# A change to a kernel

A Trainium2 kernel in raw Bass for eight cores. Each change is traced through the code before it is run; then its result is given, and at the end why.

## The inputs

From the reference program:

~~~python
D_MODEL = 1024
BATCH = 32
SEQ = 256
DEPTH = 1
DEC_BATCH = 4
DEC_SEQ = 1024
GRID_W = 64
CHUNK = 128
N_RET_HEADS = 4
RET_DK = D_MODEL // 8
RET_DV = D_MODEL // 4
RET_QK = N_RET_HEADS * RET_DK
RET_V = N_RET_HEADS * RET_DV
N_SG_GROUPS = 4
SG_WIDTH = D_MODEL
SG_GROUP = SG_WIDTH // N_SG_GROUPS
D_FF = ((8 * D_MODEL // 3 + 127) // 128) * 128
N_MOD = 9
ROPE_THETA = 10000.0
EPS = 1e-6
IN_SIZES = (RET_QK, RET_QK, RET_V, RET_V, SG_WIDTH, SG_WIDTH, 2 * D_MODEL)
IN_WIDTH = sum(IN_SIZES)
IN_SPLITS = tuple(int(s) for s in np.cumsum(IN_SIZES)[:-1])
def setup_inputs(seed: int = 0) -> dict:
    key = jax.random.key(seed)
    ks = jax.random.split(key, 24)
    nrm = lambda k, s, sc=1.0: jax.random.normal(k, s, jnp.float32) * sc
    D = D_MODEL
    base_logit = jnp.log(2.0 ** (5.0 + jnp.arange(N_RET_HEADS, dtype=jnp.float32)) - 1.0)
    return {
        "x_prompt": nrm(ks[0], (BATCH, SEQ, D)),
        "x_sample": nrm(ks[1], (DEC_BATCH, DEC_SEQ, D)),
        "state_ret_fwd": nrm(ks[2], (DEC_BATCH, DEPTH, N_RET_HEADS, RET_DK, RET_DV), 0.3),
        "state_ret_bwd": nrm(ks[3], (DEC_BATCH, DEPTH, N_RET_HEADS, RET_DK, RET_DV), 0.3),
        "c": nrm(ks[4], (DEC_BATCH, D)),
        "c_ctx": nrm(ks[5], (D,)),
        "w_ada": nrm(ks[6], (DEPTH, D, N_MOD * D), 0.3 * D ** -0.5),
        "b_ada": nrm(ks[7], (DEPTH, N_MOD * D), 0.1),
        "g_norm": 1.0 + nrm(ks[8], (DEPTH, 6, D), 0.1),
        "w_ffn1_in": nrm(ks[9], (DEPTH, D, 2 * D_FF), D ** -0.5),
        "w_ffn1_out": nrm(ks[10], (DEPTH, D_FF, D), D_FF ** -0.5),
        "w_in": nrm(ks[11], (DEPTH, D, IN_WIDTH), D ** -0.5),
        "ret_decay_logit": base_logit[None, None, :] + nrm(ks[12], (DEPTH, 2, N_RET_HEADS), 0.1),
        "g_ret": 1.0 + nrm(ks[13], (DEPTH, RET_V), 0.1),
        "w_ret_br": nrm(ks[14], (DEPTH, RET_V, D), RET_V ** -0.5),
        "g_sg": 1.0 + nrm(ks[15], (DEPTH, SG_WIDTH), 0.1),
        "b_sg": nrm(ks[16], (DEPTH, SG_WIDTH), 0.02),
        "w_sp": nrm(ks[17], (DEPTH, N_SG_GROUPS, CHUNK, CHUNK), CHUNK ** -0.5),
        "b_sp": 1.0 + nrm(ks[18], (DEPTH, N_SG_GROUPS, CHUNK), 0.1),
        "w_sg_br": nrm(ks[19], (DEPTH, SG_WIDTH, D), SG_WIDTH ** -0.5),
        "w_out": nrm(ks[20], (DEPTH, D, D), D ** -0.5),
        "w_ffn2_in": nrm(ks[21], (DEPTH, D, 2 * D_FF), D ** -0.5),
        "w_ffn2_out": nrm(ks[22], (DEPTH, D_FF, D), D_FF ** -0.5),
    }
~~~

## The kernel

This version passes the check below. Parts that the changes do not touch are left out, as marked.

~~~python
import numpy as np
from contextlib import ExitStack
import concourse.bass as bass
import concourse.mybir as mybir
from concourse.bass_utils import run_bass_kernel_spmd
F32 = mybir.dt.float32
BF16 = mybir.dt.bfloat16
AF = mybir.ActivationFunctionType
ALU = mybir.AluOpType
D = 1024
DFF = 2816
NTOK = 1536
EPS = 1e-6
NSLOT = 12
NJ = 22
# ... lines 16 to 21 left out
def slot_index():
    names = [("ada", r, q) for r in range(9) for q in range(4)]
    for L in (0, 2):
        names += [("w1", L, j) for j in range(NJ)]
        names += [("w2", L, s) for s in range(NJ // 2)]
    names += [("k", s) for s in range(2)] + [("q", s) for s in range(2)]
    for nm in ("v", "g", "vs"):
# ... lines 29 to 32 left out
    return {name: i for i, name in enumerate(names)}
class Marks:
# ... lines 35 to 41 left out
    def up(self, sem, *names, step=1):
        self.count[sem] = self.count.get(sem, 0) + step
        for name in names:
            self.value[name] = (sem, self.count[sem])
        return self.sems.get(sem), step
    def need(self, eng, *names):
        out = []
        for name in names:
            if name in self.value:
                sem, v = self.value[name]
                if v > self.passed.get((eng, sem), 0):
                    self.passed[(eng, sem)] = v
                    out.append((self.sems.get(sem), v))
        return out
# ... lines 56 to 58 left out
class Ring:
# ... lines 60 to 63 left out
    def restart(self):
        self.i = 0
        self.frees = {}
    def take(self, group, *frees):
        b = self.i % self.n
        self.i += 1
        before = self.frees.get(b, ())
        self.frees[b] = frees
        self.place[group] = b
        return b, before
    def take2(self, group, *frees):
# ... lines 75 to 77 left out
        before = self.frees.get(b, ()) + self.frees.get(b + 1, ())
        self.frees[b] = self.frees[b + 1] = frees
        self.place[group] = b
        return b, before
    def give(self, b, n, group, *frees):
        before = ()
        for i in range(b, b + n):
            before += self.frees.get(i, ())
            self.frees[i] = frees
# ... lines 87 to 100 left out
def chunks(G):
    return range(0, 8) if G == 0 else range(8, 12)
def tiles(G):
    return (0, 1) if G == 0 else (2,)
def order(on):
    on("setup")
    for c in range(4):
        on("sq", 0, c)
    on("ada0")
    on("pre", 0, 0)
    for c in range(4):
        on("pre", 0, c + 1)
        on("T", 0, c)
# ... lines 114 to 134 stand in the diff
            on("sq", 1, c - 2)
            on("pre", 1, c - 2)
        on("post", 0, c)
        if 3 <= c < 8:
            on("T", 1, c - 3)
    on("y3", 0, 0)
    on("T", 1, 5)
    on("sq", 1, 7)
    on("pre", 1, 7)
    on("y3", 0, 1)
    on("T", 1, 6)
    on("sq", 1, 8)
    on("pre", 1, 8)
    on("y3", 0, 2)
    on("post", 0, 9)
    on("T", 1, 7)
    on("y3", 0, 3)
    on("post", 0, 10)
    on("y3", 0, 4)
    on("K", 0, 7)
    on("post", 0, 11)
    on("sq", 1, 9)
    on("pre", 1, 9)
    on("T", 1, 8)
    on("K", 0, 6)
    on("UB", 7)
    on("sq", 1, 10)
    on("pre", 1, 10)
    on("T", 1, 9)
    on("K", 0, 5)
    on("UB", 6)
    on("sq", 1, 11)
    on("pre", 1, 11)
    on("T", 1, 10)
    on("K", 0, 4)
    on("UB", 5)
    on("T", 1, 11)
    for c in range(3, -1, -1):
        on("K", 0, c)
        on("UB", c + 1)
# ... lines 175 to 180 stand in the diff
            if first <= i - 2 <= last:
# ... lines 182 to 187 stand in the diff
                on("qd", G, i - 1)
            if first <= i - 3:
                on("rgT", G, i - 3)
            if first <= i - 2 <= last:
                on("norm", G, i - 2)
            if first <= i - 1 <= last:
                on("sc", G, i - 1)
            if i <= last:
                on("qa", G, i)
            if first <= i - 1 <= last:
# ... lines 198 to 209 stand in the diff
            on("sp", G, e, t)
        for e in range(8):
            for t in tiles(G):
                on("gates", G, e, t)
        if G == 0:
            for c in range(8):
                on("W", 0, c)
                if c >= 2:
                    on("sq", 2, c - 2)
                    on("pre", 2, c - 2)
                on("post", 1, c)
                if c >= 3:
                    on("T", 2, c - 3)
                if c % 2:
                    on("K", 1, 11 - c // 2)
                    if c > 1:
                        on("UB", 12 - c // 2)
            for c in (6, 7):
                on("sq", 2, c)
                on("pre", 2, c)
                on("T", 2, c - 1)
            on("UB", 8)
            on("T", 2, 7)
    for j in range(7):
        if j < 4:
            on("W", 1, 8 + j)
        if 2 <= j < 6:
            on("sq", 2, 6 + j)
            on("pre", 2, 6 + j)
        if j < 4:
            on("post", 1, 8 + j)
        on("hid", 2, j, 0)
        if j >= 3:
            on("T", 2, 5 + j)
        on("hid", 2, j, 1)
    for j in range(7):
        on("hid", 2, j, 2)
    for j in range(7, NJ):
        for t in range(3):
            on("hid", 2, j, t)
    for c in range(12):
        on("y", 2, c)
        on("post", 2, c)
    on("end")
def build_program():
# ... lines 255 to 258 left out
    x_in = dram("x_in", [NTOK, D])
# ... lines 260 to 264 left out
    s0_d = dram("s0", [2, 128, 1024])
# ... lines 266 to 268 left out
    st_out = dram("st_out", [3, 2, 2, 128, 1024], kind="ExternalOutput")
# ... lines 270 to 272 left out
    with es:
        def sb(name, shape, dt=F32):
            return es.enter_context(nc.sbuf_tensor("sb_" + name, shape, dt))
        U = sb("U", [128, 35840], BF16)
        Wt = [sb(f"W{i}", [128, 2048], BF16) for i in range(NSLOT)]
        hT = sb("hT", [128, 8, NTOK], BF16)
        xb = sb("xb", [128, 4, 1024])
        RA = sb("RA", [128, 1024])
        RB = sb("RB", [128, 1024])
        RG = sb("RG", [128, 1024])
        t1 = sb("t1", [128, 1024])
        xn = sb("xn", [128, 2, 1024], BF16)
        junk = sb("junk", [128, 1024], BF16)
        tmp3 = sb("tmp3", [128, 3, 512])
        SS = [sb("Sa", [128, 1024]), sb("Sb", [128, 1024])]
        Sfbf = sb("Sfbf", [128, 1024], BF16)
        MT = sb("MT", [128, 512])
        C = sb("C", [128, 8, 128])
        qdec = sb("qdec", [128, 2, 512], BF16)
        wspT = sb("wspT", [128, 4, 128], BF16)
        identB = sb("identB", [128, 128], BF16)
        cT32 = sb("cT32", [128, 8, 32], BF16)
# ... lines 295 to 303 left out
        xst = U[:, 11264:35840].bitcast(F32).rearrange("p (c d) -> p c d", d=1024)
        setf = U[:, 0:11264].bitcast(F32)
        small = setf[:, 0:NS]
        lgt = setf[:, 688:696]
        lg = setf[:, 696:704]
        karg = setf[:, 704:712]
        earg = setf[:, 720:1232]
        qe = setf[:, 1232:2256].rearrange("p (a e) -> p a e", e=512)
        bsp_b = setf[:, 2256:2768]
        wsp_n = U[:, 5536:6048].rearrange("p (g j) -> p g j", j=128)
# ... lines 314 to 321 stand in the diff
            return U[:, o:o + 1024]
        def Sb_(c):
            o = 8192 + c * 1024 if c < 8 else 20480 + (c - 8) * 1024
            return U[:, o:o + 1024]
        def k_(c):
            o = 24576 + (c if c < 8 else c - 8) * 512
            return U[:, o:o + 512]
# ... lines 329 to 335 left out
        rg = U[:, 30720:31744]
        kw = [U[:, 31744:32256], U[:, 32256:32768]]
        r_t = xn[:].rearrange("p a d -> p (a d)").bitcast(F32)
        sgl_ = [sgl, xb[:, 3, :]]
# ... lines 340 to 360 left out
        def ct_b(c_):
            if c_ == 7:
                return 0
            if c_ == 11:
                return 2
            return (1 if c_ < 8 else 2) if c_ % 2 else 0
# ... lines 367 to 372 left out
        def before_b(c_):
            return ("ld_s0b",) if c_ == 7 else ("Sf", 7) if c_ == 11 else ("Sb", c_ + 1)
        def before_f(c_):
            return ("ld_s0f",) if c_ == 0 else ("Sb", 8) if c_ == 8 else ("Sf", c_ - 1)
        def n_b(c_):
            return 7 - c_ if c_ < 8 else 27 - c_
# ... lines 379 to 391 stand in the diff
        slots = Slots()
        def pe_prog(pe):
            held = []
            def W(name):
                return Wt[slots.at(name) % NSLOT]
            def mm(out, lhsT, rhs, start, stop, *names):
# ... lines 398 to 400 left out
            def feat(group, b, before, wname, c0, rhs, ready, last, *names):
                for k in range(8):
# ... lines 403 to 405 left out
                    done = [slots.free(wname)] if last and k == 7 else []
                    mm(ps[:, b, :], w[:, k * 256 + c0:k * 256 + c0 + 128], rhs(k), k == 0, k == 7, *([group, *names] if k == 7 else []), *done)
            def toks(group, b, before, wname, cidx, last, inform):
                t_ = slice(cidx * 128, (cidx + 1) * 128)
                for k in range(8):
# ... lines 411 to 414 left out
                    names = [slots.free(nm)] if last and k % 4 == 3 else []
# ... lines 416 to 418 left out
            def toks2(group, wname, cidx, last, *frees, at=None):
                b, before = banks.take2(group, *frees) if at is None else banks.give(at, 2, group, *frees)
                for half in range(2):
                    toks(group, b + half, before, wname + (half,), cidx, last, half == 1)
            def setup():
# ... lines 424 to 428 left out
                for nm, row in (("RG", RG), ("RA", RA), ("RB", RB)):
                    b, before = banks.take2((nm + "_ps",), (nm + "0",))
                    for half in range(2):
                        for w in m.need("pe", ("ld_mod0",), ("onesf",), *before):
                            pe.wait_ge(*w)
                        mm(ps[:, b + half, :], onesf, row[0:1, half * 512:(half + 1) * 512], True, True, *([(nm + "_ps",)] if half else []))
                b, before = banks.take(("rs_ps",), ("C",))
# ... lines 436 to 438 left out
            def ada0():
                for r in (1, 0):
                    b, before = banks.take2(("mod_ps", r), ("mod_read", r))
                    for q in range(4):
                        nm = ("ada", r, q)
# ... lines 444 to 449 left out
            def ada(r):
                b, before = banks.take(("ada_ps", r), ("adar", r))
                for k in range(8):
                    for q in range(4):
                        nm = ("ada", r, q)
                        w = W(nm)
                        for x in m.need("pe", *before, ("w", nm), ("cT32",)):
# ... lines 457 to 460 left out
                        mm(ps[32 * q:32 * q + 32, b, 0:256], cT32[:, k, :], w[:, k * 256:(k + 1) * 256], k == 0, k == 7, *names)
            def T(L, cidx):
# ... lines 463 to 465 left out
                src = xn[:, (L * 12 + cidx) % 2, :]
                for k in range(8):
                    for w in m.need("pe", *before, ("xn", L, cidx), ("identB",)):
# ... lines 469 to 471 left out
            def hid(L, j, t):
# ... lines 473 to 476 left out
                b, before = banks.take(("b_ps", L, j, t), ("hid", L, j, t))
                feat(("b_ps", L, j, t), b, before, ("w1", L, j), 128, rhs, ready, t == 2)
            def y_mm(L, cidx, kk, half, b, before, last):
                nm = ("w2", L, kk // 2)
                w = W(nm)
                for x in m.need("pe", *before, ("w", nm), ("hid", L, 21, cidx // 4)):
                    pe.wait_ge(*x)
                names = [slots.free(nm)] if last and kk % 2 and half else []
                if kk == NJ - 1 and half:
                    names.append(("y_ps", L, cidx))
                o = (kk % 2) * 1024 + half * 512
                mm(ps[:, b + half, :], hidden[:, kk, cidx * 128:(cidx + 1) * 128], w[:, o:o + 512], kk == 0, kk == NJ - 1, *names)
            def y(L, cidx):
                b, before = banks.take2(("y_ps", L, cidx), ("y_read", L, cidx))
                for kk in range(NJ):
                    for half in range(2):
                        y_mm(L, cidx, kk, half, b, before, cidx == 11)
            def y3(L, part):
                if part == 0:
                    held[:] = [banks.take2(("y_ps", L, 9 + i), ("y_read", L, 9 + i)) for i in range(3)]
                for kk in range(8 * part, 8 * part + 8) if part < 2 else range(16, NJ):
                    for i in range(3) if part < 2 else (part - 2,):
                        for half in range(2):
                            y_mm(L, 9 + i, kk, half, *held[i], i == 2)
            def K(G, cidx):
                last = cidx == chunks(G)[0]
                group = ("k_ps", cidx)
                b, before = banks.give(banks.at(("T_ps", 1, 6)), 1, group, ("k_read", 7)) if cidx == 7 else banks.take(group, ("k_read", cidx))
                toks(("k_ps", cidx), b, before, ("k", G), cidx, last, True)
                toks2(("v_ps", cidx), ("v", G), cidx, last, ("v", cidx))
# ... lines 507 to 511 left out
            def UB(cidx):
                outer(("ub_ps", cidx), cidx, ("kbw", cidx), *banks.take2(("ub_ps", cidx), ("Sb", cidx)))
            def q(G, cidx):
                b, before = banks.give(7, 1, ("q_ps", cidx), ("q_read", cidx))
                toks(("q_ps", cidx), b, before, ("q", G), cidx, cidx == chunks(G)[-1], True)
# ... lines 517 to 536 left out
            def o(G, cidx):
                b, before = banks.give(0, 2, ("o_ps", cidx), ("normed", cidx))
                for h in range(4):
# ... lines 540 to 545 left out
                    for w in m.need("pe", ("qTd", cidx, 0), ("Sfbf", cidx)):
                        pe.wait_ge(*w)
                    mm(out, qTd[0][:, hs], Sfbf[:, ev], False, False)
                    for w in m.need("pe", ("qTd", cidx, 1), ("Sbbf", cidx)):
                        pe.wait_ge(*w)
                    mm(out, qTd[1][:, hs], Sb_(cidx)[:, ev], False, True, *([("o_ps", cidx)] if h == 3 else []))
            def rgT(G, cidx):
                b, before = banks.give(7, 1, ("rgT_ps", cidx), ("rgT", cidx))
                out = ps[:, b, :].bitcast(BF16)
                for e in range(8):
                    for w in m.need("pe", *before, ("rg", cidx)):
                        pe.wait_ge(*w)
                    ins = pe.transpose(out=out[:, e * 128:(e + 1) * 128], in_=rg[:, e * 128:(e + 1) * 128], identity=identB[:])
                ins.then_inc(*m.up("pe_sum", ("rgT_ps", cidx)))
            def vs(G, cidx):
                toks2(("vs_ps", cidx), ("vs", G), cidx, cidx == chunks(G)[-1], ("gvs", cidx), at={0: 2, 1: 4, 8: 2, 9: 4}.get(cidx))
            def u(G, e, t):
                last = t == tiles(G)[-1]
                b, before = banks.take(("u_ps", e, t), ("u", e, t))
                feat(("u_ps", e, t), b, before, ("u", G, e // 2), (e % 2) * 128, lambda k: hT[:, k, t * 512:(t + 1) * 512], [("hT", 1, 4 * t + 3)], last and e % 2 == 1)
            def sp(G, e, t):
                b, before = banks.take(("sp_ps", e, t), ("sp_read", e, t))
                for i, cidx in enumerate(range(4 * t, 4 * t + 4)):
                    for w in m.need("pe", *before, ("vn", cidx), ("wspT",)):
                        pe.wait_ge(*w)
                    mm(ps[:, b, i * 128:(i + 1) * 128], vn_(cidx)[:, e * 128:(e + 1) * 128], wspT[:, e // 2, :], True, True, *([("sp_ps", e, t)] if i == 3 else []))
            def gates(G, e, t):
                last = t == tiles(G)[-1]
# ... lines 574 to 578 left out
                feat(("gs_ps", e, t), b, before, ("gt", G, e), 128, hx, [], last)
# ... lines 580 to 582 left out
                feat(("sg_ps", e, t), b, before, ("br", G, e), 128, lambda k: su_[G][:, k, gt], [("su", 7, t)], last)
            def Wo(G, cidx):
                last = cidx == chunks(G)[-1]
                b, before = banks.take2(("y_ps", 1, cidx), ("y_read", 1, cidx))
                for kk in range(8):
                    nm = ("wo", G, kk // 2)
                    for half in range(2):
# ... lines 590 to 592 left out
                        names = [slots.free(nm)] if last and kk % 2 and half else []
# ... lines 594 to 597 left out
            steps = {"setup": setup, "ada0": ada0, "ada": ada, "T": T, "hid": hid, "y": y, "y3": y3, "K": K, "UB": UB, "q": q, "g": g, "kq": kq, "uf": uf, "sc": sc, "o": o, "rgT": rgT, "vs": vs, "u": u, "sp": sp, "gates": gates, "W": Wo}
            def on(name, *args):
                slots.stage += 1
                if name in steps:
                    steps[name](*args)
            slots.stage = 0
            order(on)
        def act_prog(a):
            junk_by = [("wspT",)]
            def setup():
# ... lines 608 to 611 left out
                a.activation(out=cT32[:].rearrange("p k (r s) -> p k r s", s=2), in_=c2.unsqueeze(2).to_broadcast([128, 8, 16, 2]), func=AF.Silu).then_inc(*m.up("act_tile", ("cT32",)))
# ... lines 613 to 615 left out
                for nm, row in (("RG", RG), ("RB", RB)):
                    for w in m.need("act", (nm + "_ps",)):
                        a.wait_ge(*w)
                    a.activation(out=two(row[:]), in_=pair(banks.at((nm + "_ps",))), func=AF.Copy).then_inc(*m.up("act_tile", (nm + "0",)))
# ... lines 620 to 637 left out
            def sq(L, cidx):
                n = L * 12 + cidx
                x = xst[:, cidx, :] if L == 0 else xb[:, (n - 12) % 4, :]
                for w in m.need("act", ("ld_xst", cidx) if L == 0 else ("x", L - 1, cidx), junk_by[0]):
# ... lines 642 to 644 left out
            def T(L, cidx):
                t = cidx // 4
                frees = [("b_ps", 0, 21, t)] if L == 1 else [("gs_ps", 7, t)] if L == 2 else []
                for w in m.need("act", ("T_ps", L, cidx), *frees):
# ... lines 649 to 651 left out
            def post(L, cidx):
# ... lines 653 to 658 left out
            def hid(L, j, t):
                i, before = tring.take(("gate", L, j, t), ("hid", L, j, t))
# ... lines 661 to 663 left out
            def K(G, cidx):
                frees = [("y_ps", 0, 11)] if G == 0 else [("ret_ps", 7, 1)]
                for w in m.need("act", ("v_ps", cidx), *frees):
                    a.wait_ge(*w)
                a.activation(out=two(v_(cidx)), in_=pair(banks.at(("v_ps", cidx))), func=AF.Copy).then_inc(*m.up("act_tile", ("v", cidx)))
            def store(n):
                done, where = (("Sb", 7 - n), (0, 1)) if n < 8 else (("Sf", n - 8), (0, 0)) if n < 16 else (("Sb", 27 - n), (0, 1)) if n < 20 else (("Sf", n - 12), (0, 0))
# ... lines 671 to 677 stand in the diff
                    store(n - 1)
                for w in m.need("act", before_b(cidx), ("cc",), ("y_ps", 0, 11) if cidx < 8 else ("ret_ps", 7, 1)):
                    a.wait_ge(*w)
                a.activation(out=Sb_(cidx), in_=S_in(n), func=AF.Identity, scale=cc[:, ct:ct + 1]).then_inc(*m.up("act_tile", ("Sbbf", cidx)))
            def kq(G, cidx):
                for w in m.need("act", ("kq_ps", cidx), *([("sc_ps", cidx - 1), ("qTd", cidx - 1, 1)] if cidx else [("y_ps", 0, 11)])):
                    a.wait_ge(*w)
                a.activation(out=kqT, in_=ps[:, banks.at(("kq_ps", cidx)), :].bitcast(BF16), func=AF.Copy).then_inc(*m.up("act_tile", ("kqT", cidx)))
            def uf(G, cidx):
# ... lines 687 to 689 left out
                frees = [("o_ps", cidx - 1)] if cidx else []
                for w in m.need("act", before_f(cidx), *frees):
                    a.wait_ge(*w)
                a.activation(out=Sfbf[:], in_=S_in(n), func=AF.Identity, scale=cc[:, ct:ct + 1]).then_inc(*m.up("act_tile", ("Sfbf", cidx)))
            def norm(G, cidx):
                b = banks.at(("o_ps", cidx))
                for h in range(4):
                    oo = ps[:, b + h // 2, (h % 2) * 256:(h % 2) * 256 + 256]
                    for w in m.need("act", ("onorm", cidx), ("rg", cidx - 1) if cidx % 8 else ("T_ps", 2, 7) if cidx else ("T_ps", 1, 11)):
# ... lines 699 to 706 left out
            def g(G, cidx):
                free = {0: ("y_ps", 0, 11), 1: ("st_x", 11), 8: ("vn", 6), 9: ("st_x", 19)}.get(cidx, ("rg", cidx - 2))
                for w in m.need("act", ("g_ps", cidx), free, ("xn", 1, 11) if G == 0 else ("xn", 2, 7)):
                    a.wait_ge(*w)
                a.activation(out=two(sgl_[cidx % 2]), in_=pair(banks.at(("g_ps", cidx))), func=AF.Silu).then_inc(*m.up("act_tile", ("sgl", cidx)))
            def vs(G, cidx):
                first, last = chunks(G)[0], chunks(G)[-1]
                if cidx == first + 1:
                    store(n_f(last))
                free = ("vn", cidx - 2) if cidx - 2 >= first else ("rg", last - 1 + cidx % 2)
# ... lines 717 to 730 left out
            steps = {"setup": setup, "sq": sq, "T": T, "post": post, "hid": hid, "K": K, "UB": UB, "rgT": rgT, "kq": kq, "uf": uf, "norm": norm, "g": g, "vs": vs, "u": u, "gates": gates}
            order(lambda name, *x: steps[name](*x) if name in steps else None)
        def dve_prog(v):
            t1_by = [("C",)]
            def setup():
# ... lines 736 to 744 left out
                v.scalar_tensor_tensor(out=two(RA[:]), in0=pair(banks.at(("RA_ps",))), scalar=1.0, in1=two(RG[:]), op0=ALU.add, op1=ALU.mult).then_inc(*m.up("dve_tile", ("RA0",)))
# ... lines 746 to 771 left out
                v.tensor_tensor(out=MT[:].rearrange("p (h i) -> p h i", i=128), in0=earg.rearrange("p (h i) -> p h i", i=128), in1=c(O_ID, 128).unsqueeze(1).to_broadcast([128, 4, 128]), op=ALU.add).then_inc(*m.up("dve_tile", ("MT0",)))
                for w in m.need("dve", ("MT0",)):
                    v.wait_ge(*w)
                v.tensor_scalar(out=MT[:], in0=MT[:], scalar1=128.0 ** -0.5, scalar2=0.0, op0=ALU.mult, op1=ALU.add).then_inc(*m.up("dve_tile", ("MT",)))
                for w in m.need("dve", ("qe",)):
                    v.wait_ge(*w)
                for a in range(2):
                    ins = v.tensor_scalar(out=qdec[:, a, :], in0=qe[:, a, :], scalar1=128.0 ** -0.5, scalar2=0.0, op0=ALU.mult, op1=ALU.add)
                ins.then_inc(*m.up("dve_tile", ("qdec",)))
                rs = ps[:, banks.at(("rs_ps",)), :]
                for e in range(8):
# ... lines 783 to 785 left out
                    ins = v.scalar_tensor_tensor(out=C[:, e, :], in0=rs[:, gs], scalar=cols[:, 16 + e:17 + e], in1=bsp_b[:, gs], op0=ALU.mult, op1=ALU.add)
                ins.then_inc(*m.up("dve_tile", ("C",)))
            def ada0():
                for half in range(2):
# ... lines 790 to 792 left out
                    v.tensor_tensor(out=t1[:, hs], in0=RG[:, hs], in1=ps[:, banks.at(("mod_ps", 1)) + half, :], op=ALU.mult).then_inc(*m.up("dve_tile", ("gmod", half), *([("mod_read", 1)] if half else [])))
                    for w in m.need("dve", ("gmod", half)):
                        v.wait_ge(*w)
                    v.tensor_tensor(out=RA[:, hs], in0=RA[:, hs], in1=t1[:, hs], op=ALU.add).then_inc(*m.up("dve_tile", ("RA", 0, 0)))
                for half in range(2):
# ... lines 798 to 800 left out
                    v.tensor_tensor(out=RB[:, hs], in0=RB[:, hs], in1=ps[:, banks.at(("mod_ps", 0)) + half, :], op=ALU.add).then_inc(*m.up("dve_tile", *([("RB", 0, 0), ("mod_read", 0)] if half else [])))
                t1_by[0] = ("RA", 0, 0)
            def ada(r):
                i = r // 3
                dst = SS[1][:, (r % 4) * 256:(r % 4) * 256 + 256]
                src = ps[:, banks.at(("ada_ps", r)), 0:256]
                kind = r % 3
                frees = [("st_row", r - 4)] if r >= 4 else []
                for w in m.need("dve", ("ada_ps", r), ("ld_quad",), *frees):
# ... lines 810 to 817 left out
            def pre(L, cidx):
                n = L * 12 + cidx
                x = xst[:, cidx, :] if L == 0 else xb[:, (n - 12) % 4, :]
                for w in m.need("dve", ("pre_rstd", L, cidx), ("RA", L, cidx // 8), ("RB", L, cidx // 8), t1_by[0]):
                    v.wait_ge(*w)
                v.scalar_tensor_tensor(out=t1[:], in0=x, scalar=rst[:, n:n + 1], in1=RA_(L, cidx)[:], op0=ALU.mult, op1=ALU.mult).then_inc(*m.up("dve_tile", ("xa", L, cidx)))
                prev = [("T_ps",) + divmod(n - 2, 12)] if n >= 2 else []
                if L == 2 and cidx in (0, 1, 8, 9):
                    prev.append(("vn", 7 if cidx < 2 else 11))
                for w in m.need("dve", ("xa", L, cidx), *prev):
                    v.wait_ge(*w)
                v.tensor_tensor(out=xn[:, n % 2, :], in0=t1[:], in1=RB_(L, cidx)[:], op=ALU.add).then_inc(*m.up("dve_tile", ("xn", L, cidx)))
                t1_by[0] = ("xn", L, cidx)
            def post(L, cidx):
                n = 36 + L * 12 + cidx
                x = xb[:, (n - 36) % 4, :]
                b = banks.at(("y_ps", L, cidx))
                for w in m.need("dve", ("post_rstd", L, cidx), ("RG", L, cidx // 8), t1_by[0]):
                    v.wait_ge(*w)
                v.scalar_tensor_tensor(out=two(t1[:]), in0=pair(b), scalar=rst[:, n:n + 1], in1=two(RG[:]), op0=ALU.mult, op1=ALU.mult).then_inc(*m.up("dve_tile", ("y_read", L, cidx)))
                for w in m.need("dve", ("y_read", L, cidx), ("ld_x", L, cidx)):
                    v.wait_ge(*w)
                v.tensor_tensor(out=x, in0=x, in1=t1[:], op=ALU.add).then_inc(*m.up("dve_tile", ("x", L, cidx)))
                t1_by[0] = ("x", L, cidx)
# ... lines 842 to 848 stand in the diff
                    v.wait_ge(*w)
                v.tensor_tensor(out=hidden[:, j, t * 512:(t + 1) * 512], in0=tmp3[:, i, :], in1=ps[:, banks.at(("b_ps", L, j, t)), :], op=ALU.mult).then_inc(*m.up("dve_tile", ("hid", L, j, t)))
            def rope_mul(src, cidx, ready, done):
                xv = src.rearrange("p (h d) -> p h d", d=128)
                x8 = src.rearrange("p (h d) -> p h d", d=64)
                for w in m.need("dve", ready, ("ld_rope",), t1_by[0]):
# ... lines 855 to 858 left out
            def rope_add(dst, cidx, ready, done, *frees):
# ... lines 860 to 862 left out
                for w in m.need("dve", ready, *frees):
# ... lines 864 to 867 left out
            def K(G, cidx):
                src = ps[:, banks.at(("k_ps", cidx)), :]
                if G == 0:
                    rope_mul(src, cidx, ("k_ps", cidx), ("k_read", cidx))
                    rope_add(k_(cidx), cidx, ("k_read", cidx), ("k", cidx), ("y_ps", 0, 11))
                else:
                    for w in m.need("dve", ("k_ps", cidx), ("uf_ps", 7), ("kq_ps", 7)):
                        v.wait_ge(*w)
                    v.tensor_copy(out=k_(cidx), in_=src).then_inc(*m.up("dve_tile", ("k", cidx), ("k_read", cidx)))
                for w in m.need("dve", ("k", cidx), ("kd",), ("ub_ps", cidx + 2) if cidx < 6 or cidx in (8, 9) else ("uf_ps", 7) if G else ("y_ps", 0, 11)):
                    v.wait_ge(*w)
                v.tensor_tensor(out=kw[cidx % 2].rearrange("p (h d) -> p h d", d=128), in0=k_(cidx).rearrange("p (h d) -> p h d", d=128), in1=kd[:, 4:8].unsqueeze(2).to_broadcast([128, 4, 128]), op=ALU.mult).then_inc(*m.up("dve_tile", ("kbw", cidx)))
            def state(psn, cidx, n, ct, d, prev, cast, done, *frees):
                b = banks.at((psn, cidx))
                for h in range(4):
                    col = 8 + ct * 8 + d * 4 + h
                    hv = slice(h * 256, (h + 1) * 256)
                    for w in m.need("dve", (psn, cidx), ("cc",), prev, cast, *frees):
                        v.wait_ge(*w)
                    ins = v.scalar_tensor_tensor(out=S_out(n)[:, hv], in0=S_in(n)[:, hv], scalar=cc[:, col:col + 1], in1=ps[:, b + h // 2, (h % 2) * 256:(h % 2) * 256 + 256], op0=ALU.mult, op1=ALU.add)
# ... lines 888 to 895 stand in the diff
                state("uf_ps", cidx, n, ct_f(cidx), 0, before_f(cidx), ("Sfbf", cidx), ("Sf", cidx), *S_free(n), *other)
            def q(G, cidx):
                src = ps[:, banks.at(("q_ps", cidx)), :]
                if G == 0:
                    rope_mul(src, cidx, ("q_ps", cidx), ("q_read", cidx))
                else:
# ... lines 902 to 904 left out
            def qa(G, cidx):
                if G == 0:
                    rope_add(qrot_(cidx), cidx, ("q_read", cidx), ("qrot", cidx), *([("kq_ps", cidx - 1)] if cidx else [("y_ps", 0, 11)]))
            def qd(G, cidx):
                for w in m.need("dve", ("kqT", cidx), ("qdec",), *([("o_ps", cidx - 1)] if cidx else [])):
                    v.wait_ge(*w)
                v.tensor_tensor(out=qTd[0], in0=qT, in1=qdec[:, 0, :], op=ALU.mult).then_inc(*m.up("dve_tile", ("qTd", cidx, 0)))
            def o(G, cidx):
# ... lines 913 to 915 left out
                for h in range(4):
                    for w in m.need("dve", ("o_ps", cidx), *([("ovar", cidx - 2)] if cidx >= 2 else []), *([("vn", 6 + i)] if G else [])):
# ... lines 918 to 930 left out
            def rg_(G, cidx):
                for w in m.need("dve", ("normed", cidx), ("sgl", cidx), *([("rgT_ps", cidx - 1)] if cidx else [("y_ps", 0, 11)])):
                    v.wait_ge(*w)
                v.tensor_tensor(out=rg, in0=r_t, in1=sgl_[cidx % 2], op=ALU.mult).then_inc(*m.up("dve_tile", ("rg", cidx)))
            def sc(G, cidx):
                for w in m.need("dve", ("sc_ps", cidx), ("MT",), *([("o_ps", cidx - 1)] if cidx else [])):
                    v.wait_ge(*w)
                v.tensor_tensor(out=Pm, in0=ps[:, banks.at(("sc_ps", cidx)), :], in1=MT[:], op=ALU.mult).then_inc(*m.up("dve_tile", ("Pm", cidx)))
            def vs(G, cidx):
# ... lines 940 to 942 left out
                for h in range(2):
                    for w in m.need("dve", ("gvs", cidx), ("vn", cidx - 2) if cidx - 2 >= chunks(G)[0] else ("ovar", chunks(G)[-1] - 1 + i)):
# ... lines 945 to 950 left out
                for w in m.need("dve", ("vmv", cidx), ("normed", chunks(G)[-1] - 1 + i)):
                    v.wait_ge(*w)
                v.tensor_scalar(out=rn[:, i, 0:1], in0=mv[:, i, 1:2], scalar1=EPS, scalar2=0.0, op0=ALU.add, op1=ALU.add).then_inc(*m.up("dve_tile", ("vvar", cidx)))
            def vn(G, cidx):
# ... lines 955 to 958 left out
                v.tensor_scalar(out=vn_(cidx), in0=src, scalar1=mv[:, i, 0:1], scalar2=rn[:, i, 0:1], op0=ALU.subtract, op1=ALU.mult).then_inc(*m.up("dve_tile", ("vn", cidx)))
            def sp(G, e, t):
                nt = len(tiles(G))
# ... lines 962 to 966 left out
                for w in m.need("dve", ("sp_ps", e, t), ("cols",), ("C",), ("su",) + prev if prev[0] >= 0 else t1_by[0]):
                    v.wait_ge(*w)
                v.scalar_tensor_tensor(out=half.rearrange("p (a q) -> p a q", q=128), in0=src, scalar=cols[:, 8 + e:9 + e], in1=C[:, e:e + 1, :].to_broadcast([128, 4, 128]), op0=ALU.mult, op1=ALU.add).then_inc(*m.up("dve_tile", ("sp_read", e, t)))
# ... lines 970 to 985 left out
            steps = {"setup": setup, "ada0": ada0, "ada": ada, "pre": pre, "post": post, "hid": hid, "K": K, "UB": UB, "q": q, "qa": qa, "qd": qd, "uf": uf, "sc": sc, "o": o, "rg": rg_, "vs": vs, "vn": vn, "sp": sp, "gates": gates}
            order(lambda name, *a: steps[name](*a) if name in steps else None)
        def pool_prog(g):
# ... lines 989 to 991 left out
            def setup():
                g.dma_start(out=wsp_n, in_=w_sp.rearrange("g i j -> i g j")).then_inc(*m.up("ld_wsp", ("ld_wsp",), step=16))
            def weights():
                while at["load"] < len(names):
# ... lines 996 to 1002 left out
                    key = name if name[0] in ("ada", "w1", "w2") else name[:1] + name[2:]
                    g.dma_start(out=Wt[i % NSLOT][:], in_=w_all[WIDX[key]]).then_inc(*m.up(f"w{i % NSLOT}", ("w", name), step=16))
# ... lines 1005 to 1013 left out
            def sq(L, cidx):
                rstd(L * 12 + cidx, ("pre_ssq", L, cidx), ("pre_rstd", L, cidx))
            def post(L, cidx):
# ... lines 1017 to 1025 left out
            def vs(G, cidx):
# ... lines 1027 to 1030 left out
            def q(G, cidx):
                frees = [("ub_ps", cidx)] if cidx - 2 < chunks(G)[0] else [("uf_ps", cidx - 2)]
                for w in m.need("pool", ("k", cidx), ("kd",), *frees):
                    g.wait_ge(*w)
                g.tensor_tensor(out=kw[cidx % 2].rearrange("p (h d) -> p h d", d=128), in0=k_(cidx).rearrange("p (h d) -> p h d", d=128), in1=kd[:, 0:4].unsqueeze(2).to_broadcast([128, 4, 128]), op=ALU.mult).then_inc(*m.up("pool_tile", ("kfw", cidx)))
            def kq(G, cidx):
                for w in m.need("pool", ("kqT", cidx), ("qdec",), *([("o_ps", cidx - 1)] if cidx else [])):
                    g.wait_ge(*w)
                g.tensor_tensor(out=qTd[1], in0=qT, in1=qdec[:, 1, :], op=ALU.mult).then_inc(*m.up("pool_tile", ("qTd", cidx, 1)))
# ... lines 1040 to 1045 left out
            def sp(G, e, t):
                if e >= 6 and t == tiles(G)[0]:
                    gain(G, e - 6)
            def gates(G, e, t):
                if e < 6 and t == tiles(G)[0]:
                    gain(G, e + 2)
            steps = {"setup": setup, "sq": sq, "post": post, "norm": norm, "vs": vs, "q": q, "kq": kq, "sp": sp, "gates": gates}
            def on(name, *args):
                at["stage"] += 1
                if name in steps:
                    steps[name](*args)
# ... lines 1057 to 1062 stand in the diff
                s.dma_start(out=RA[0:1, :], in_=mod0_d[1]).then_inc(*m.up("ld_mod0", step=16))
                s.dma_start(out=RG[0:1, :], in_=mod0_d[2]).then_inc(*m.up("ld_mod0", ("ld_mod0",), step=16))
                s.dma_start(out=small[:, O_ID:O_A], in_=small_d[:, O_ID:O_A]).then_inc(*m.up("ld_id", ("ld_id",), step=16))
# ... lines 1066 to 1081 stand in the diff
                s.dma_start(out=dst[:], in_=rows_s[r, sl:sl + 1, :].partition_broadcast(128)).then_inc(*m.up("ld_" + nm, done, step=16))
# ... lines 1083 to 1089 stand in the diff
            def ada(r):
                for w in m.need("sp", ("adar", r)):
                    s.wait_ge(*w)
                for q in range(4):
# ... lines 1094 to 1121 stand in the diff
                for w in m.need("sp", ("x", L, cidx)):
                    s.wait_ge(*w)
# ... lines 1124 to 1132 stand in the diff
                    for w in m.need("sp", ("hid", 0, 21, 2)):
                        s.wait_ge(*w)
                    s.dma_start(out=rope_t, in_=rope_d).then_inc(*m.up("ld_rope", ("ld_rope",), step=16))
# ... lines 1136 to 1142 stand in the diff
        m.sems = {name: es.enter_context(nc.semaphore(name)) for name in sorted(m.count)}
        m.restart()
        banks.restart()
        tring.restart()
        block = es.enter_context(nc.Block())
        block.tensor(pe_prog)
        block.scalar(act_prog)
# ... lines 1150 to 1167 left out
def kernel(x_prompt, x_sample, state_ret_fwd, state_ret_bwd, c, c_ctx, w_ada, b_ada, g_norm,
# ... lines 1169 to 1189 left out
    base_small[:, O_GRET:O_GRET + 8] = f(g_ret)[0].reshape(8, 128).T
    base_small[:, O_GSG:O_GSG + 8] = f(g_sg)[0].reshape(8, 128).T
    base_small[:, O_BSG:O_BSG + 8] = f(b_sg)[0].reshape(8, 128).T
# ... lines 1193 to 1205 left out
    col0 = {"q": 0, "k": 512, "v": 1024, "g": 2048, "u": 3072, "vs": 4096}
    for name, i in widx.items():
        kind, dst = name[0], w_all[i]
        if kind == "ada":
            o = name[1] * D + name[2] * 256
            dst.reshape(128, 8, 256)[:] = ada_v[:, :, o:o + 256]
        elif kind == "w1":
# ... lines 1213 to 1215 left out
        elif kind == "w2":
            dst.reshape(128, 2, D)[:] = w2_v[name[1]][:, 2 * name[2]:2 * name[2] + 2]
        elif kind == "wo":
            dst.reshape(128, 2, D)[:] = wo_v[:, 2 * name[1]:2 * name[1] + 2]
        elif kind == "u":
            o = col0["u"] + name[1] * 256
            dst.reshape(128, 8, 256)[:] = in_v[:, :, o:o + 256]
        elif kind in ("br", "gt"):
# ... lines 1224 to 1234 left out
    for cid in range(8):
# ... lines 1236 to 1242 left out
        x_in = np.ascontiguousarray(np.concatenate([xa, x_prompt[pb_], x_prompt[pc_]], axis=0))
# ... lines 1244 to 1249 left out
        s0 = np.zeros((2, 128, 1024), np.float32)
        if smp is not None:
# ... lines 1252 to 1254 left out
            s0[0] = state_ret_fwd[smp, 0].transpose(1, 0, 2).reshape(128, 1024)
            s0[1] = state_ret_bwd[smp, 0].transpose(1, 0, 2).reshape(128, 1024)
        m = dict(shared)
        m.update({"x_in": x_in, "small": sm, "rope": rope, "s0": s0})
# ... lines 1259 to 1282 left out
~~~

## The check

Each version is built for the chip and then run in the instruction-level simulator with its race detector on. The run must end, and the outputs must be finite and agree with the reference within bounds. A version can fail by a data race, a semaphore race, a deadlock, NaN or inf, wrong values, a read of memory that it has not written, or a refusal by the build. The simulator fills memory that was never written with NaN and refuses most reads of bytes that still belong to an earlier tile. The race detector takes semaphore waits and drains, with what follows from them, as order. Queue order serves between TensorE's matmuls and transposes, except in the row-tile case below; on another engine it does not order a compute instruction's write after an earlier compute instruction's read, whatever the distance. It also counts as data races, when nothing orders them, two engines on one PSUM bank and 32-partition quadrant, reads included; two matmuls from different row tiles of one tiling mode into one bank and quadrant; and two Pool instructions in which different Q7 cores both read or both write the same 16 partitions, the cores being counted from each operand's start partition. A wait on an engine's compute instruction covers its earlier compute instructions. Most reads of SBUF or PSUM bytes last written under another tensor's name are refused, padding included.

## Change 1, to the kernel above

~~~diff
--- before.py
+++ after.py
@@ -114,21 +114,27 @@
         if c < 2:
             on("ada", c)
         on("sq", 0, c + 4)
-    for t in range(3):
-        for j in range(4):
-            c = 4 * t + 4 + j
-            if c + 1 < 12:
-                on("pre", 0, c + 1)
-            on("hid", 0, j, t)
-            if c < 12:
-                on("T", 0, c)
-            if c + 4 < 12:
-                on("sq", 0, c + 4)
-    for j in range(4, NJ):
+    for i, (j, t) in enumerate([(j, 0) for j in range(4)] + [(j, t) for j in range(8) for t in range(2) if j > 3 or t]):
+        if i < 3:
+            on("pre", 0, i + 5)
+        elif 11 <= i < 15:
+            on("pre", 0, i - 3)
+        on("hid", 0, j, t)
+        if i < 4:
+            on("T", 0, i + 4)
+        elif 12 <= i:
+            on("T", 0, i - 4)
+        if 7 <= i < 11:
+            on("sq", 0, i + 1)
+        if i == 11:
+            on("ada", 2)
+    for j in range(8):
+        on("hid", 0, j, 2)
+    for j in range(8, NJ):
         for t in range(3):
             on("hid", 0, j, t)
-        if j % 2 == 0 and j <= 16:
-            on("ada", j // 2)
+        if j % 2 == 0 and j <= 18:
+            on("ada", j // 2 - 1)
     for c in range(9):
         on("y", 0, c)
         if c >= 2:
@@ -175,6 +181,7 @@
     on("UB", 0)
     for G in range(2):
         first, last = chunks(G)[0], chunks(G)[-1]
+        blocks = [(e, t) for e in range(8) for t in tiles(G)]
         for i in range(first, last + 4):
             if i <= last:
                 on("q", G, i)
@@ -182,6 +189,9 @@
                 on("o", G, i - 2)
             if i == last + 2:
                 on("vs", G, first)
+            if i == last + 3:
+                on("vs", G, first + 1)
+                on("u", G, *blocks[0])
             if first <= i - 1 <= last:
                 on("kq", G, i - 1)
                 on("uf", G, i - 1)
@@ -198,12 +208,11 @@
                 on("g", G, i - 1)
             if first <= i - 2 <= last:
                 on("rg", G, i - 2)
-        for c in chunks(G)[1:]:
+        on("vn", G, first)
+        for c in chunks(G)[2:]:
             on("vs", G, c)
             on("vn", G, c - 1)
         on("vn", G, last)
-        blocks = [(e, t) for e in range(8) for t in tiles(G)]
-        on("u", G, *blocks[0])
         for i, (e, t) in enumerate(blocks):
             if i + 1 < len(blocks):
                 on("u", G, *blocks[i + 1])
@@ -314,8 +323,8 @@
         ones = U[:, 6048:6176]
         cT128 = U[:, 6176:7200].rearrange("p (k r) -> p k r", r=128)
         onesf = setf[0:1, 3600:3728]
-        RA_ = lambda L, c: RG if L == 0 and c >= 8 else RA
-        RB_ = lambda L, c: SS[0] if L == 0 and c >= 8 else RB
+        RA_ = lambda L, c: RA if L == 2 or c < 8 else SS[1] if L else RG
+        RB_ = lambda L, c: RB if L == 2 or c < 8 else SS[0]
         quad = xb[:].rearrange("p a d -> p (a d)")[:, 0:3840].rearrange("p (r e) -> p r e", e=256)
         def v_(c):
             o = c * 1024 if c < 8 else 16384 + (c - 8) * 1024
@@ -379,13 +388,11 @@
         def n_f(c_):
             return 8 + c_ if c_ < 8 else 12 + c_
         def S_out(n):
-            return SS[(n // 2) % 2]
+            return xb[:, 0, :] if n < 2 else SS[(n // 2) % 2][:]
         def S_in(n):
-            if n == 8:
-                return xb[:, 2, :]
-            return SS[(n // 2) % 2 if n % 2 or n == 0 else 1 - (n // 2) % 2][:]
+            return xb[:, 0, :] if n == 0 else xb[:, 2, :] if n == 8 else S_out(n if n % 2 else n - 1)
         def S_free(n):
-            return [("st_s", n - 3)] if n % 2 == 0 and n not in (0, 2) else []
+            return [("st_s", n - 3)] if n % 2 == 0 and n > 4 else [("xn", 1, 11)] if n in (2, 4) else []
         m = Marks()
         banks = Ring(8)
         tring = Ring(3)
@@ -671,7 +678,7 @@
                 cidx, d = done[1], where[1]
                 for w in m.need("act", done):
                     a.wait_ge(*w)
-                a.dma_start(out=st_out[cidx // 4, (cidx % 4) // 2, d], in_=S_out(n)[:]).then_inc(*m.up(f"st_s{(n // 2) % 2}", ("st_s", n), step=16))
+                a.dma_start(out=st_out[cidx // 4, (cidx % 4) // 2, d], in_=S_out(n)).then_inc(*m.up(f"st_s{(n // 2) % 2 if n > 1 else 2}", ("st_s", n), step=16))
             def UB(cidx):
                 ct, n = ct_b(cidx), n_b(cidx)
                 if n % 2 == 0 and n not in (0, 16):
@@ -842,7 +849,7 @@
             def hid(L, j, t):
                 i = tring.at(("gate", L, j, t))
                 if L == 0:
-                    frees = [("C",), ("qdec",), ("MT",), ("cT32",)] + ([("xn", 0, 11)] if j >= 4 else [])
+                    frees = [("C",), ("qdec",), ("MT",), ("cT32",)] + ([("xn", 0, 11)] if j >= 8 else [("xn", 0, 7)] if j == 7 else [])
                 else:
                     frees = [("ret_ps", 7, 2), ("sg_ps", 7, 2)] + ([("y_ps", 1, 11), ("vn", 11)] if j >= 6 else [])
                 for w in m.need("dve", ("b_ps", L, j, t), ("silu", L, j, t), *frees):
@@ -888,8 +895,7 @@
                 ins.then_inc(*m.up("dve_tile", done))
             def UB(cidx):
                 n = n_b(cidx)
-                other = [("st_row", r) for r in (5, 6, 7, 8)] if n == 2 else []
-                state("ub_ps", cidx, n, ct_b(cidx), 1, before_b(cidx), ("Sbbf", cidx), ("Sb", cidx), *S_free(n), *other)
+                state("ub_ps", cidx, n, ct_b(cidx), 1, before_b(cidx), ("Sbbf", cidx), ("Sb", cidx), *S_free(n))
             def uf(G, cidx):
                 n = n_f(cidx)
                 other = [("Sb", 0)] if n == 8 else []
@@ -1057,6 +1063,8 @@
                 weights()
             order(on)
         def sp_prog(s):
+            def load_xst(i):
+                s.dma_start(out=xst[:, i, :], in_=x_in[i * 128:(i + 1) * 128, :]).then_inc(*m.up(f"ld_xst{i}", ("ld_xst", i), step=16))
             def setup():
                 s.dma_start(out=small[:, O_P127:NS], in_=small_d[:, O_P127:NS]).then_inc(*m.up("ld_small", ("ld_small",), step=16))
                 s.dma_start(out=RB[0:1, :], in_=mod0_d[0]).then_inc(*m.up("ld_mod0", step=16))
@@ -1066,16 +1074,19 @@
                 s.dma_start(out=lgt, in_=rows_d[:, R_LG:R_LG + 8].partition_broadcast(128)).then_inc(*m.up("ld_lgt", ("ld_lgt",), step=16))
                 s.dma_start(out=small[:, O_A:O_P127], in_=small_d[:, O_A:O_P127]).then_inc(*m.up("ld_tab", ("ld_tab",), step=16))
                 s.dma_start(out=bsp_b, in_=rows_d[:, R_BSP:R_BSP + 512].partition_broadcast(128)).then_inc(*m.up("ld_bsp", ("ld_bsp",), step=16))
-                for i in range(4):
-                    s.dma_start(out=xst[:, i, :], in_=x_in[i * 128:(i + 1) * 128, :]).then_inc(*m.up(f"ld_xst{i}", ("ld_xst", i), step=16))
+                load_xst(0)
                 for w in m.need("sp", ("quad0",)):
                     s.wait_ge(*w)
                 for q in range(4):
                     s.dma_start(out=quad[32 * q:32 * q + 2].rearrange("p r e -> p (r e)"), in_=quad_d[q]).then_inc(*m.up("ld_quad", ("ld_quad",), step=16))
+                for w in m.need("sp", ("w", ("ada", 1, 3))):
+                    s.wait_ge(*w)
+                for i in range(1, 4):
+                    load_xst(i)
                 for w in m.need("sp", ("w", ("ada", 0, 2))):
                     s.wait_ge(*w)
                 for i in range(4, 8):
-                    s.dma_start(out=xst[:, i, :], in_=x_in[i * 128:(i + 1) * 128, :]).then_inc(*m.up(f"ld_xst{i}", ("ld_xst", i), step=16))
+                    load_xst(i)
             def row(dst, nm, r, sl, done, *frees):
                 for w in m.need("sp", ("st_row", r), *frees):
                     s.wait_ge(*w)
@@ -1083,7 +1094,7 @@
             def load_x(n):
                 L, cidx = divmod(n, 12)
                 src = x_in if L == 0 else xs
-                held = [("rg", 7)] if n == 15 else [("rg", 11)] if n == 23 else [("Sf", 0), ("Sfbf", 0)] if n == 14 else []
+                held = [("rg", 7)] if n == 15 else [("rg", 11)] if n == 23 else [("Sf", 0), ("Sfbf", 0)] if n == 14 else [("st_s", 1), ("Sb", 5), ("Sbbf", 5)] if n == 12 else []
                 for w in m.need("sp", *([("st_x", n - 12)] if L else [("adar", 8)]), *held, *([("st_x", n - 4), ("xn",) + divmod(n + 8, 12)] if n >= 4 else [])):
                     s.wait_ge(*w)
                 s.dma_start(out=xb[:, n % 4, :], in_=src[cidx * 128:(cidx + 1) * 128, :]).then_inc(*m.up(f"ld_x{n % 4}", ("ld_x", L, cidx), step=16))
@@ -1094,28 +1105,37 @@
                     s.dma_start(out=rows_s[r, :, q * 256:(q + 1) * 256], in_=SS[1][32 * q:32 * q + 2, (r % 4) * 256:(r % 4) * 256 + 256]).then_inc(*m.up(f"st_row{r}", ("st_row", r), step=16))
                 if r == 1:
                     for i in range(8, 12):
-                        s.dma_start(out=xst[:, i, :], in_=x_in[i * 128:(i + 1) * 128, :]).then_inc(*m.up(f"ld_xst{i}", ("ld_xst", i), step=16))
+                        load_xst(i)
                     row(SS[0], "s0", 0, 1, ("RB", 0, 1))
                     row(RG, "RG", 1, 1, ("RA", 0, 1), ("RA", 0, 0))
                 if r == 2:
                     row(RG, "RG", 2, 0, ("RG", 0, 0), ("xn", 0, 11))
-                    s.dma_start(out=SS[0][:], in_=s0_d[1]).then_inc(*m.up("ld_s0", ("ld_s0b",), step=16))
                 if r == 4:
                     row(RB, "RB", 3, 0, ("RB", 1, 0), ("xn", 0, 11))
                     row(RA, "RA", 4, 0, ("RA", 1, 0), ("xn", 0, 11))
                 if r == 8:
-                    for n in range(2):
+                    row(SS[0], "s0", 3, 1, ("RB", 1, 1), ("xn", 0, 11))
+                    row(SS[1], "s1", 4, 1, ("RA", 1, 1), *[("st_row", i) for i in (5, 6, 7, 8)])
+                    for n in range(3):
                         load_x(n)
             def pre(L, cidx):
-                if cidx == 7 and L:
-                    row(RB, "RB", 3 * L, 1, ("RB", L, 1), ("xn", L, 7))
-                    row(RA, "RA", 3 * L + 1, 1, ("RA", L, 1), ("xn", L, 7))
-                if cidx == 11 and L == 1:
-                    for w in m.need("sp", ("st_x", 10), ("xn", 1, 10)):
+                if (L, cidx) == (2, 7):
+                    row(RB, "RB", 6, 1, ("RB", 2, 1), ("xn", 2, 7))
+                    row(RA, "RA", 7, 1, ("RA", 2, 1), ("xn", 2, 7))
+                if L == 1 and cidx < 9:
+                    load_x(cidx + 3) if cidx + 3 < 12 else None
+                if L == 1 and cidx in (8, 10):
+                    for w in m.need("sp", ("st_x", cidx), ("xn", 1, cidx)):
                         s.wait_ge(*w)
-                    s.dma_start(out=xb[:, 2, :], in_=s0_d[0]).then_inc(*m.up("ld_s0", ("ld_s0f",), step=16))
+                    s.dma_start(out=xb[:, cidx - 8, :], in_=s0_d[1 if cidx == 8 else 0]).then_inc(*m.up("ld_s0", ("ld_s0b",) if cidx == 8 else ("ld_s0f",), step=16))
+            def K(G, cidx):
+                if cidx == 0:
                     row(RB, "RB", 6, 0, ("RB", 2, 0), ("xn", 1, 11))
                     row(RA, "RA", 7, 0, ("RA", 2, 0), ("xn", 1, 11))
+                    row(RG, "RG", 5, 0, ("RG", 1, 0), ("x", 0, 11))
+            def qa(G, cidx):
+                if cidx in (4, 5):
+                    load_x(8 + cidx)
             def post(L, cidx):
                 n = L * 12 + cidx
                 dst = y_out if L == 2 else xs
@@ -1124,9 +1144,9 @@
                 s.dma_start(out=dst[cidx * 128:(cidx + 1) * 128, :], in_=xb[:, n % 4, :]).then_inc(*m.up(f"st_x{n % 4}", ("st_x", n), step=16))
                 if cidx == 7:
                     row(RG, "RG", 3 * L + 2, 1, ("RG", L, 1))
-                if cidx == 11 and L < 2:
-                    row(RG, "RG", 3 * L + 5, 0, ("RG", L + 1, 0))
-                if n + 2 < 36:
+                if (L, cidx) == (1, 11):
+                    row(RG, "RG", 8, 0, ("RG", 2, 0))
+                if L and n + 2 < 36:
                     load_x(n + 2)
             def y(L, cidx):
                 if L == 0 and cidx == 0:
@@ -1136,7 +1156,7 @@
             def end():
                 for w in m.need("sp", ("st_s", 21), ("st_s", 23), *[("st_x", n) for n in range(32, 36)]):
                     s.wait_ge(*w)
-            steps = {"setup": setup, "ada": ada, "pre": pre, "post": post, "y": y, "end": end}
+            steps = {"setup": setup, "ada": ada, "pre": pre, "post": post, "K": K, "qa": qa, "y": y, "end": end}
             order(lambda name, *a: steps[name](*a) if name in steps else None)
         for prog in (pe_prog, act_prog, dve_prog, pool_prog, sp_prog):
             prog(Dry())
~~~

### Trace

1. Hunks, in order.
 - `order`, hid: layer 0 `hid` runs j 0–7 for t 0 and 1, then t 2; `ada(2)` at i=11, `ada(3..8)` at even j 8–18. Touches `Wt` slots, `hidden`, `xn`, `hT`.
 - `order`, G loop: `vs(first+1)` and the first `u` move to i=last+3, before `rgT(last)`. Touches PSUM banks and rn/mv.
 - `RA_`, `RB_`: layer 1, c>=8 read `SS[1]`, `SS[0]`.
 - `S_out/S_in/S_free`: n=0,1 live in `xb[:, 0, :]`; n=2,4 wait `("xn", 1, 11)`.
 - `store`: n=1 uses a new semaphore `st_s2`.
 - DVE `hid` frees: j 4–6 wait on no xst, j=7 on `xn 0,7`.
 - DVE `UB`: the st_row waits go.
 - SP: `load_xst` order with a wait on `("ada",1,3)`; `load_x` moved to `ada(8)`, `pre(1,·)` and `qa(4,5)`; `held` for n=12; rows and s0 loads moved; `K` and `qa` steps added.

2. First hunk, indices. The list gives i=0–3 (0..3,0), 4–7 (0..3,1), 8 (4,0), 9 (4,1), 10 (5,0), 11 (5,1), 12–15 (6,0),(6,1),(7,0),(7,1). `pre` makes 5,6,7 at i=0–2 and 8–11 at i=11–14; `T` makes 4–7 at i=0–3 and 8–11 at i=12–15; `sq` makes 8–11 at i=7–10. Each occurs once. `hid(0,1)` at i=4 follows T 7; t=2 follows T 11. `pre(0,10)` at i=13 waits T_ps 8, made at i=12; `pre(0,11)` at i=14 waits T_ps 9, made at i=13. No circle appears.

3. Do held weights exceed 12 slots? w1 is freed only at t=2, so w1 0–7 stay. By first use the order is ada 1 and 0 (8 names), w1 0–3 (8–11), w1 4,5 (12,13), ada 2 (14–17), w1 6,7 (18,19). Index 19 needs index 7 freed, an ada 0 name. Index 20 (w1 8) needs index 8 (w1 0), freed at `hid(0,2)`, which is issued before `hid(8,0)`. Live at most: 8 + 4 = 12, exactly enough. The Pool loader's gate is left out; the indices allow progress.

4. Does `hidden` now overwrite something live? Taking `hidden` as 22 rows of 1536 from the start of U (its definition is left out, 22×1536=33792 fits), j=4 covers 6144..7680, j=6 ends at 10752, and xst starts at 11264. j=4 hits `cT128` 6176..7200, `ones` and `onesf` to 7456. `ones` feeds rs_ps, read before `("C",)`. `cT128` feeds mod_ps, whose result DVE consumes in `ada0` before any `hid`. `onesf` feeds the row broadcasts, consumed for RA0 and RB0 before that too. j=7 is 10752..12288, overlapping xst chunk 0 (11264..13312); `("xn",0,7)` on DVE follows the xa and rstd of chunk 0, so both ACT's square and DVE's read are finished. j>=8 keeps `xn 0,11`. Safe.

5. Does SP jam at `ada(2)`? `row(RG, ..., ("xn", 0, 11))` waits at i=11 for DVE's i=14. That needs xst 8–11, RG and SS[0] rows, all issued in SP's `ada(1)`. No later SP step is needed, so it clears.

6. SP setup: is the wait on `("w",("ada",1,3))` racing with the next load of slot 3? That load is index 15 and needs PE's release of (1,3) in `ada(1)`, behind `T(0,1)`, which needs xn 0,1, hence xst 1, issued after SP's wait. The wait is ordered before the next increments. Index 18, for the older wait on (0,2), keeps its number and is queued on Pool behind index 12, which needs `ada(1)` as well.

7. `SS[1]` as an RA row. `ada` writes it in quarters, and `st_row` DMAs read it. The row load lists `st_row` 5–8 and `row` adds st_row 4; writes of r>=4 waited on `st_row r-4`, so 0–3 are covered through them. `SS[0]` is loaded after `xn 0,11`, its last layer 0 read. The `ld_s1` name comes from `sorted(m.count)`.

8. Are loads sharing `ld_s0` ordered? RB(0,1)=16, RB(1,1)=32, s0b=48, s0f=64. RB(1,1) is issued after xn 0,11, past the RB(0,1) wait. s0b follows `xn 1,8`, past the RB(1,1) wait. s0f follows `xn 1,10`; in DVE order `UB(7)` precedes `pre(1,10)`, and `UB(7)` waits on ld_s0b and on `("Sbbf",7)`, which follows ACT's wait. The Trainium skill's DMA page warns that an intermediate count shared by two DMAs in flight proves nothing; here no two are in flight together while a wait is pending.

9. State through `xb0`. s0b goes in after st_x 8 and xn 1,8, so x of chunk 8 (slot 8%4=0) is stored and consumed. UB(7), n=0, and UB(6), n=1, work in place after the ACT cast. UB(5), n=2, reads `S_out(1)`=xb0, writes SS[1]; `pre(1,11)` comes before UB(5) in DVE's order, so `xn 1,11` is reachable. n=4 writes SS[0], last read by xn 1,11. n=6 waits st_s 3, n=8 waits st_s 5: the right buffers. n=16 reads `S_out(15)`=SS[1], as before. Why may the st_row waits go? SS[1] was reloaded after them and xn 1,11 follows.

10. `load_x(12)` at qa(4) waits st_s 1, Sb 5, Sbbf 5: the DMA read, the DVE read and the ACT read of xb0. All occur in the K phase, earlier. `load_x(13)` needs st_x 9, xn 1,9. `post(1,0)` then loads 14, with Sf 0 and Sfbf 0.

11. Early `load_x`. `ada(8)` loads 0–2, each after `adar 8`, when `quad` is dead. `pre(1,c)` loads c+3: n=4 at c=1 waits st_x 0 and xn 1,0; post(0,0) and post(0,1) were issued before. n=11 at pre(1,8) waits st_x 7, xn 1,7. post(0,4), issued in the same trip c=4 as pre(1,2), already has its load from trip 3. At pre(1,8) s0b waits st_x 8, issued in post(0,8), earlier on SP. At pre(1,10) st_x 10 comes from post(0,10), earlier. No circle.

12. Rows: RG(1,0) moves to `K(0,0)` after x 0,11, and post(1,0) is later. RB/RA(2,0) wait xn 1,11, and only pre(1,0..7) read RB/RA. K(1,c) never has cidx 0. SP's row at pre(2,7) is kept.

13. Second hunk. ACT `vs(first+1)` waits `("rg", last)`, made by DVE at i=last+2 from norm at the same trip: earlier. DVE's wait on ovar and normed of `last` is also met earlier. Banks: `give(4,2)` collects earlier frees. `u` takes the same ring bank as before, since `give` does not advance `i` and the counts of takes are unchanged; if it is bank 7, `rgT` collects `("u",...)` in `before`. ACT issues u before rgT, so this clears unless ACT's `u` waits on `rgT(last)`; ACT's `u` lines are left out. DVE still runs vs 1, vn 0, vs 2, vn 1 in that order.

14. `st_s2` gets one store, waited by load_x(12); the final wait on 21 and 23 leaves none uncovered. `S_out` now returns an AP, and `store` and `state` use it consistently.

15. Weighing: no printed line yields a fault. The riskiest new access is the s0b state in `xb0`, closed by `[("st_s", 1), ("Sb", 5), ("Sbbf", 5)]` and the st_x 8 / xn 1,8 wait. The remaining doubt lies in the unseen ACT `u` frees and the weight loader. The forecast is a pass.

Verdict before the run: it passes the check (chance of passing: 75 in 100).

### Result

The version passed the check. It also gave the right result on a Trainium2 chip.

## Why change 1 passed

A near version failed with a semaphore race:

~~~text
SemaphoreRace: Activation (I-7603) increments semaphore 143:st_s0 from 16 to 32 and is not ordered after SP (I-11156)'s wait for it >= 16, which can be met by Activation (I-7583) (incremented it to 16) and also by this update: on hardware the wait may pass after either.
~~~

From that version to this one:

~~~diff
--- before.py
+++ after.py
@@ -679,5 +679,5 @@
                 for w in m.need("act", done):
                     a.wait_ge(*w)
-                a.dma_start(out=st_out[cidx // 4, (cidx % 4) // 2, d], in_=S_out(n)).then_inc(*m.up(f"st_s{(n // 2) % 2}", ("st_s", n), step=16))
+                a.dma_start(out=st_out[cidx // 4, (cidx % 4) // 2, d], in_=S_out(n)).then_inc(*m.up(f"st_s{(n // 2) % 2 if n > 1 else 2}", ("st_s", n), step=16))
             def UB(cidx):
                 ct, n = ct_b(cidx), n_b(cidx)
~~~

The place most easily broken is the store of state n=1. `S_out` now returns `xb[:, 0, :]` for n<2, and `load_x(12)` overwrites that buffer, so SP has a new wait: `[("st_s", 1), ("Sb", 5), ("Sbbf", 5)] if n == 12`. The three names cover the store's read, the DVE read and the ACT read.

The new wait needs a count that no store racing with it can supply. Under the old name `st_s{(n // 2) % 2}`, n=1 shares `st_s0` with n=5. The n=1 store takes it to 16 and the n=5 store to 32. SP waits for 16 at `qa(4)`, while ACT issues the n=5 store in the K phase, held by no wait on SP. The near version's message shows this: Activation raises `st_s0` from 16 to 32, unordered after SP's wait for at least 16. The message gives counts, and the code names the stores: ACT issues them in order of n, so I-7583, the first on `st_s0`, is the n=1 store, and I-7603, the second, is the n=5 store.

`if n > 1 else 2` puts n=1 alone on `st_s2`, so 16 there means that store has landed. The deciding rule is the message's: an increment able to meet a wait that did not count it must be ordered after that wait or after the increments the wait counted. The Trainium skill's DMA page gives the hazard behind it: two DMAs in flight on one semaphore can fill a count early.

The trace in hindsight. Steps 9, 10 and 14 decided it: the xb0 reads, the three names on `load_x(12)`, and the semaphore with a single store. Step 14 did not say why one store matters, namely that n=5 would otherwise share the count.

Step 13 is right that DVE's order is kept, but false in saying that `u` takes the same ring bank because "the counts of takes are unchanged". `vs` of the chunks from first+2 on has no fixed bank, so `toks2` calls `take2` for them. Those takes used to come before the first `u` and now come after it, so fewer takes precede that `u` and the same bank does not follow. The slip is harmless, since `take` hands back the frees of whichever bank it picks and `give` collects those of the bank it names.

Steps 3 and 13 left the loader's gate and ACT's `u` lines open; the pass settles both for the simulator, and the right result on the chip shows that run ended.

To carry over. When a change adds a wait on one DMA store's completion, check whether a later store increments the same semaphore without being ordered after that wait or after the increments it counted; if so, such an order or a semaphore of its own for the store cures it.
